# A change to a kernel

A Trainium2 kernel in Tile for eight cores. Each change is traced through the code before it is run; then its result is given, and at the end why.

## The inputs

From the reference program:

~~~python
D_MODEL = 2048
BATCH = 1
SEQ = 256
DEPTH = 1
D_MIX = D_MODEL
D_CONF = D_MIX // 2
D_SC = D_MIX - D_CONF
CONF_KERNEL = 31
SC_KERNEL = 3
D_IN_PROJ = 2 * D_CONF + 3 * D_SC
PEER_HEADS = 8
N_KEYS = 128
N_EXPERTS = N_KEYS * N_KEYS
D_KEY = 256
D_HALF = D_KEY // 2
TOPK_HALF = 16
TOPK = 16
TOKEN_BLOCK = 128
LN_EPS = 1e-5
DEEPNORM_ALPHA = (2.0 * DEPTH) ** 0.25
DEEPNORM_BETA = (8.0 * DEPTH) ** -0.25
kernel_name = 'hybrid_conformer_shortconv_peer_layer'
_drawn_inputs = setup_float32
def setup_float32(seed: int = 0) -> dict:
    key = jax.random.key(0)
    ks = jax.random.split(key, 20)
    f32 = jnp.float32
    L = DEPTH
    def nrm(k, shape, scale):
        return jax.random.normal(k, shape, f32) * scale
    return {
        'x': jax.random.normal(ks[0], (BATCH, SEQ, D_MODEL), f32),
        'w_in': nrm(ks[1], (L, D_MODEL, D_IN_PROJ), D_MODEL ** -0.5),
        'b_in': nrm(ks[2], (L, D_IN_PROJ), 0.02),
        'conf_conv_w': nrm(ks[3], (L, CONF_KERNEL, D_CONF), CONF_KERNEL ** -0.5),
        'conf_conv_b': nrm(ks[4], (L, D_CONF), 0.02),
        'conf_ln_g': 1.0 + nrm(ks[5], (L, D_CONF), 0.02),
        'conf_ln_b': nrm(ks[6], (L, D_CONF), 0.02),
        'sc_conv_w': nrm(ks[7], (L, SC_KERNEL, D_SC), SC_KERNEL ** -0.5),
        'sc_conv_b': nrm(ks[8], (L, D_SC), 0.02),
        'w_out': nrm(ks[9], (L, D_MIX, D_MODEL), D_MIX ** -0.5 * DEEPNORM_BETA),
        'b_out': nrm(ks[10], (L, D_MODEL), 0.02),
        'ln1_g': 1.0 + nrm(ks[11], (L, D_MODEL), 0.02),
        'ln1_b': nrm(ks[12], (L, D_MODEL), 0.02),
        'w_q': nrm(ks[13], (L, D_MODEL, PEER_HEADS * D_KEY), D_MODEL ** -0.5),
        'sub_keys': nrm(ks[14], (L, PEER_HEADS, 2, N_KEYS, D_HALF), D_HALF ** -0.5),
        'peer_u': nrm(ks[15], (L, N_EXPERTS, D_MODEL), D_MODEL ** -0.5),
        'peer_v': nrm(ks[16], (L, N_EXPERTS, D_MODEL), DEEPNORM_BETA),
        'ln2_g': 1.0 + nrm(ks[17], (L, D_MODEL), 0.02),
        'ln2_b': nrm(ks[18], (L, D_MODEL), 0.02),
    }
def setup_float32(seed=0):
    import zlib
    import numpy as np
    out = dict(_drawn_inputs(seed))
    spreads = {}
    factors = {'conf_ln_g': 2.901, 'conf_ln_b': 3.508, 'sc_conv_b': 2.734, 'ln2_g': 2.826, 'ln2_b': 2.842}
    for name, (base, spread) in spreads.items():
        noise = np.random.default_rng([zlib.crc32(name.encode()), seed]).standard_normal(out[name].shape)
        drawn = base * np.exp(spread * noise) if base else spread * noise
        out[name] = __import__('jax').numpy.asarray(drawn.astype(out[name].dtype))
    for name, factor in factors.items():
        out[name] = (out[name] * factor).astype(out[name].dtype)
    return out
def setup_inputs():
    return {k: jnp.asarray(v).astype(jnp.bfloat16) for k, v in setup_float32(0).items()}
~~~

## The kernel

This version passes the check below. Parts that the changes do not touch are left out, as marked.

~~~python
import numpy as np
import ml_dtypes
import concourse.bass as bass
import concourse.tile as tile
from concourse import mybir
BF = mybir.dt.bfloat16
F16 = mybir.dt.float16
F32 = mybir.dt.float32
U32 = mybir.dt.uint32
AF = mybir.ActivationFunctionType
OP = mybir.AluOpType
AX = mybir.AxisListType
GROUPS = [list(range(8))]
ALL = ("core_a", "core_b", "hbm")
ALPHA = 2.0 ** 0.25
EPS = 1e-5
NEG = -3.0e38
def input_shard_spec():
    return {
        "conf_conv_w": (None, None, ALL),
        "conf_conv_b": (None, ALL),
        "sc_conv_w": (None, None, ALL),
        "sc_conv_b": (None, ALL),
        "w_out": (None, None, ALL),
        "b_out": (None, ALL),
        "w_q": (None, None, ALL),
        "sub_keys": (None, ALL, None, None, None),
        "peer_u": (None, ALL, None),
        "peer_v": (None, ALL, None),
    }
def _constants():
    c = np.zeros((128, 128 * 11), np.float32)
    c[:, 0:128] = np.eye(128)
    c[:, 128:256] = np.arange(128)[None, :]
    p = np.arange(128)
    for g in range(8):
        c[p, 256 + g * 128 + g * 16 + p % 16] = 1.0
    c[:, 1280:1408] = 0.125 * ((p[:, None] % 16) == (p[None, :] % 16))
    return c.astype(ml_dtypes.bfloat16)
def kernel(tc, ins, outs):
    nc = tc.nc
    out = outs[0]
    pid = nc.partition_id()
    pidv = nc.vector.partition_id()
    pidg = nc.gpsimd.partition_id()
    const_d = nc.inline_tensor(_constants())
    E = mybir.EngineType
    from contextlib import ExitStack
    with ExitStack() as st:
        per = st.enter_context(tc.sbuf_pool(name="per", bufs=1))
        ust = st.enter_context(tc.sbuf_pool(name="ust", bufs=5))
        utp = st.enter_context(tc.sbuf_pool(name="utp", bufs=16))
        pst = st.enter_context(tc.psum_pool(name="pst", bufs=2))
        psm = st.enter_context(tc.psum_pool(name="psm", bufs=5))
        psf = st.enter_context(tc.psum_pool(name="psf", bufs=1))
        st.enter_context(tc.manual_schedule(engines={E.PE, E.Activation, E.DVE, E.SP, E.Pool}))
        def gate(dma, trigger):
            tc.add_manual_dep(dma.ins, trigger.ins.name, mybir.DependencyInfo(mybir.DependencyClass.Sync, mybir.DependencyReason.DATA), reason="send first")
        cst = per.tile([128, 256], BF, name="cst")
        identb = cst[:, 0:128]
        iota = cst[:, 128:256]
        ident16 = per.tile([128, 128], F16, name="ident16")
        ones16 = per.tile([128, 128], F16, name="ones16")
        comb = per.tile([128, 128], F32, name="comb")
        vec = per.tile([128, 128], BF, name="vec")
        vecb = per.tile([128, 128], BF, name="vecb")
        vecT = per.tile([128, 48], F32, name="vecT")
        vecbT = per.tile([128, 52], F32, name="vecbT")
        keysT = per.tile([128, 2, 128], BF, name="keysT")
        r_mine = [per.tile([128, 258 + 8 * j], F16, name=f"r_mine{j}") for j in range(2)]
        r_all = [per.tile([128, 8, 258 + 8 * j], F16, name=f"r_all{j}") for j in range(2)]
        rt_mine = per.tile([128, 2, 260], F16, name="rt_mine")
        rt_all = per.tile([128, 2, 260], F16, name="rt_all")
        lnb = per.tile([128, 2, 256], F16, name="lnb")
        rstd_r = per.tile([128, 256], F16, name="rstd_r")
        mean_r = per.tile([128, 256], F32, name="mean_r")
        tiny = per.tile([128, 96], F32, name="tiny")
        qT = per.tile([128, 2, 256], F16, name="qT")
        s_sb = per.tile([128, 4, 128], F32, name="s_sb")
        dgp = st.enter_context(tc.sbuf_pool(name="dgp", bufs=2))
        wp = st.enter_context(tc.sbuf_pool(name="wp", bufs=3))
        p1 = tc.sbuf_pool(name="p1", bufs=1)
        ph1 = p1.__enter__()
        x_sb = ph1.tile([128, 2, 2048], BF, name="x_sb")
        xT = ph1.tile([128, 16, 256], BF, name="xT")
        win = ph1.tile([128, 5, 16, 128], BF, name="win")
        wout = ph1.tile([128, 16, 256], BF, name="wout")
        wq = ph1.tile([128, 16, 256], BF, name="wq")
        diag = ph1.tile([128, 34, 128], BF, name="diag")
        glu = ph1.tile([128, 288], F16, name="glu")
        scp = ph1.tile([128, 258], F16, name="scp")
        sg = ph1.tile([128, 256], F32, name="sg")
        cc_sb = ph1.tile([128, 256], F32, name="cc_sb")
        cs_sb = ph1.tile([128, 256], F32, name="cs_sb")
        sq = ph1.tile([128, 2, 256], BF, name="sq")
        a_mine = ph1.tile([128, 264], F16, name="a_mine")
        s_mine = ph1.tile([128, 256], F16, name="s_mine")
        a_all = ph1.tile([128, 8, 264], F16, name="a_all")
        s_all = ph1.tile([128, 8, 256], F16, name="s_all")
        a_n = ph1.tile([128, 8, 256], F16, name="a_n")
        yT = ph1.tile([128, 8, 256], F16, name="yT")
        keys = ph1.tile([128, 2, 128], BF, name="keys")
        r_tmp = ph1.tile([128, 2, 256], F16, name="r_tmp")
        xresg = ph1.tile([128, 2, 256], F32, name="xresg")
        xres = ph1.tile([128, 2, 256], F32, name="xres")
        ones32 = per.tile([128, 128], F32, name="ones32")
        dum = per.tile([128, 8], F32, name="dum")
        x = ins["x"]
        w_in = ins["w_in"]
        win_v = w_in[0].rearrange("(k p) (s c) -> p s k c", p=128, s=5)
        peer_u = ins["peer_u"][0].rearrange("(e p) d -> e p d", p=128)
        peer_v = ins["peer_v"][0].rearrange("(e p) d -> e p d", p=128)
        w_out_v = ins["w_out"][0].rearrange("(k p) c -> p k c", p=128)
        b_in = ins["b_in"][0].rearrange("(s c) -> s c", s=5)
        def load_win(s, lo, hi):
            return nc.sync.dma_start(out=win[:, s, lo:hi], in_=win_v[:, s, lo:hi, bass.ds(pid * 128, 128)])
        nc.vector.memset(ones16[:], 1.0)
        nc.vector.memset(vec[:], 0.0)
        nc.vector.memset(vecb[:], 0.0)
        nc.vector.memset(dum[:], 0.0)
        nc.scalar.dma_start(out=cst[:], in_=const_d[:, 0:256])
        nc.sync.dma_start(out=x_sb[:, 0, :], in_=x[0, 0:128, :])
        nc.sync.dma_start(out=vec[0:5, :], in_=b_in[:, bass.ds(pid * 128, 128)])
        nc.sync.dma_start(out=x_sb[:, 1, :], in_=x[0, 128:256, :])
        nc.scalar.dma_start(out=vec[5:36, :], in_=ins["conf_conv_w"][0])
        nc.scalar.dma_start(out=vec[36:37, :], in_=ins["conf_conv_b"][:, :])
        nc.gpsimd.dma_start(out=vec[37:40, :], in_=ins["sc_conv_w"][0])
        nc.gpsimd.dma_start(out=vec[40:41, :], in_=ins["sc_conv_b"][:, :])
        nc.gpsimd.dma_start(out=vec[41:43, :], in_=ins["b_out"][0].rearrange("(a c) -> a c", c=128))
        load_win(1, 0, 8)
        load_win(1, 8, 16)
        load_win(0, 0, 8)
        load_win(0, 8, 16)
        load_win(3, 0, 16)
        load_win(4, 0, 16)
        load_win(2, 0, 16)
        nc.gpsimd.dma_start(out=vecb[0:8, :], in_=ins["conf_ln_g"][0].rearrange("(a c) -> a c", c=128))
        nc.gpsimd.dma_start(out=vecb[8:16, :], in_=ins["conf_ln_b"][0].rearrange("(a c) -> a c", c=128))
        nc.gpsimd.dma_start(out=vecb[16:32, :], in_=ins["ln1_g"][0].rearrange("(a c) -> a c", c=128))
        nc.gpsimd.dma_start(out=vecb[32:48, :], in_=ins["ln1_b"][0].rearrange("(a c) -> a c", c=128))
        ln1_own = bass.ds(pid * 2, 2)
        nc.gpsimd.dma_start(out=vecb[48:50, :], in_=ins["ln1_g"][0].rearrange("(a c) -> a c", c=128)[ln1_own, :])
        nc.gpsimd.dma_start(out=vecb[50:52, :], in_=ins["ln1_b"][0].rearrange("(a c) -> a c", c=128)[ln1_own, :])
        nc.gpsimd.dma_start(out=keys[:], in_=ins["sub_keys"][0, 0].rearrange("h n c -> n h c"))
        nc.scalar.activation(dum[:, 0:1], dum[:, 1:2], AF.Sigmoid)
        nc.vector.tensor_copy(ident16[:], identb)
        mhalf = per.tile([128, 2], F32, name="mhalf")
        nc.vector.memset(mhalf[:], -0.5)
        nc.vector.memset(ones32[:], 1.0)
        ebase = per.tile([128, 16], F32, name="ebase")
        nc.vector.memset(ebase[:], float(np.e))
        nc.vector.memset(glu[:, 0:30], 0.0)
        nc.vector.memset(scp[:, 0:2], 0.0)
        pw = psf.tile([128, 128], F32, name="pr")
        def warm(n):
            for _ in range(n):
                nc.tensor.matmul(pw[:], lhsT=ones16[:], rhs=ones16[:], start=True, stop=True)
        warm(28)
        def x_transpose(tt, h):
            pt = pst.tile([128, 8, 128], BF, name="pt")
            for k in range(8):
                nc.tensor.transpose(pt[:, k], x_sb[:, tt, (h * 8 + k) * 128:(h * 8 + k + 1) * 128], identb)
            dst = xT[:, h * 8:(h + 1) * 8, tt * 128:(tt + 1) * 128]
            if h == 0:
                nc.vector.tensor_copy(dst, pt[:])
            else:
                nc.scalar.copy(dst, pt[:])
        x_transpose(0, 0)
        x_transpose(0, 1)
        x_transpose(1, 0)
        x_transpose(1, 1)
        pv = pst.tile([128, 128], BF, name="pt")
        nc.tensor.transpose(pv[:], vec[:], identb)
        nc.vector.tensor_copy(vecT[:], pv[:, 0:48])
        def col(i):
            return vecT[:, i:i + 1]
        def colb(i):
            return vecbT[:, i:i + 1]
        for k in range(31):
            if k < 26:
                nc.vector.tensor_scalar(diag[:, k], identb, col(5 + k), None, OP.mult)
            else:
                nc.scalar.activation(diag[:, k], identb, AF.Copy, scale=col(5 + k))
        hp = {}
        def in_proj(s, lo=0, hi=16):
            if lo == 0:
                hp[s] = psm.tile([128, 256], F32, name="mm")
            for k in range(lo, hi):
                nc.tensor.matmul(hp[s][:], lhsT=win[:, s, k, :], rhs=xT[:, k, :], start=(k == 0), stop=(k == 15))
        in_proj(1)
        nc.scalar.activation(sg[:], hp[1][:], AF.Sigmoid, bias=col(1))
        in_proj(0)
        nc.vector.scalar_tensor_tensor(glu[:, 30:286], hp[0][:], col(0), sg[:], OP.add, OP.mult)
        nc.scalar.activation(dum[:, 0:1], dum[:, 1:2], AF.Silu)
        for k in range(3):
            nc.vector.tensor_scalar(diag[:, 31 + k], identb, col(37 + k), None, OP.mult)
        for j in range(2):
            nc.vector.tensor_scalar(
                xres[:, j], xT[:, bass.ds(pidv * 2 + j, 1), :].rearrange("p a t -> p (a t)"), ALPHA, col(41 + j), OP.mult, OP.add
            )
        pc = psm.tile([128, 256], F32, name="mm")
        for k in range(31):
            nc.tensor.matmul(pc[:], lhsT=diag[:, k], rhs=glu[:, k:k + 256], start=(k == 0), stop=(k == 30))
        nc.scalar.activation(sq[:, 0], pc[:], AF.Square, bias=col(36))
        nc.vector.tensor_scalar(a_mine[:, 0:256], pc[:], col(36), None, OP.add)
        def send_stats(dst, v_list, q_list, n):
            ps = psm.tile([128, 4], F32, name="mm")
            m = len(v_list)
            for tt in range(2):
                for o, lst in ((0, v_list), (2, q_list)):
                    for j in range(m):
                        nc.tensor.matmul(ps[:, o + tt:o + tt + 1], lhsT=lst[j][:, tt * 128:(tt + 1) * 128], rhs=ones16[:, 0:1], start=(j == 0), stop=(j == m - 1))
            d32 = dst.bitcast(F32)
            nc.vector.tensor_scalar(d32[:, 0:2], ps[:, 0:2], 1.0 / n, None, OP.mult)
            nc.scalar.activation(d32[:, 2:4], ps[:, 2:4], AF.Copy, bias=EPS / 8, scale=1.0 / n)
        in_proj(3, 0, 4)
        send_stats(a_mine[:, 256:264], [a_mine[:, 0:256]], [sq[:, 0]], 1024)
        def bcast(cc, i, dst, src):
            return cc.remote_dma_broadcast_einops(dst[:].bitcast(U32), src[:].bitcast(U32), remote_sem=cc.sems[i], repeat="R p f -> S p R f")
        def ln_stats(every, off, base):
            t = tiny[:, base:base + 16]
            nc.vector.tensor_reduce(t[:, 0:4], every[:, :, off:off + 8].bitcast(F32).rearrange("p r s -> p s r"), AX.X, OP.add)
            for tt in range(2):
                nc.vector.scalar_tensor_tensor(t[:, 4 + tt:5 + tt], t[:, tt:tt + 1], t[:, tt:tt + 1], t[:, 2 + tt:3 + tt], OP.mult, OP.subtract)
            nc.vector.tensor_scalar(t[:, 4:6], t[:, 4:6], -1.0, EPS, OP.mult, OP.max)
            nc.gpsimd.tensor_tensor(t[:, 8:10], t[:, 4:6], mhalf[:], OP.pow)
        def diag_rows(dst, v, f32=False):
            dg = dgp.tile([128, 2, 128], F32 if f32 else F16, name="dg32" if f32 else "dg")
            one = ones32 if f32 else ones16
            for j in range(2):
                nc.vector.tensor_scalar(dg[:, j], ident16[:], v[:, j:j + 1], None, OP.mult)
            ps = psm.tile([128, 256], F32, name="mm")
            nc.tensor.matmul(ps[:], lhsT=one[:], rhs=dg[:].rearrange("p a b -> p (a b)"), start=True, stop=True)
            nc.scalar.copy(dst, ps[:])
        def ln_rows():
            t = tiny[:, 0:16]
            nc.vector.tensor_tensor(t[:, 10:12], t[:, 0:2], t[:, 8:10], OP.mult)
            diag_rows(lnb[:, 0, :], t[:, 8:10])
            diag_rows(lnb[:, 1, :], t[:, 10:12])
        un = {}
        def load_u(et):
            un[et] = ust.tile([128, 2048], BF, name="un")
            return nc.sync.dma_start(out=un[et][:], in_=peer_u[et])
        with tc.collective(replica_groups=GROUPS, shared_outs=[a_all[:], s_all[:]], sems=2) as cc:
            inc_a = bcast(cc, 0, a_all, a_mine)
            trig_a = cc.last_trigger
            gate(nc.sync.dma_start(out=wout[:, 8:16], in_=w_out_v[:, 8:16]), trig_a)
            nc.sync.dma_start(out=wout[:, 0:8], in_=w_out_v[:, 0:8])
            load_u(0)
            cc.wait_inc(cc.sems[0], inc_a, acquire=[a_all[:]])
            in_proj(3, 4, 16)
            pv2 = pst.tile([128, 128], BF, name="pt")
            nc.tensor.transpose(pv2[:], vecb[:], identb)
            nc.vector.tensor_copy(vecbT[:], pv2[:, 0:52])
            pk = pst.tile([128, 2, 128], BF, name="pt")
            for h in range(2):
                nc.tensor.transpose(pk[:, h], keys[:, h], identb)
            nc.vector.tensor_copy(keysT[:], pk[:])
            nc.scalar.activation(cc_sb[:], hp[3][:], AF.Identity, bias=col(3))
            in_proj(4)
            ln_stats(a_all, 256, 0)
            nc.vector.scalar_tensor_tensor(scp[:, 2:258], hp[4][:], col(4), cc_sb[:], OP.add, OP.mult)
            in_proj(2, 0, 6)
            ln_rows()
            in_proj(2, 6, 16)
            pc2 = psm.tile([128, 256], F32, name="mm")
            for k in range(3):
                nc.tensor.matmul(pc2[:], lhsT=diag[:, 31 + k], rhs=scp[:, k:k + 256], start=(k == 0), stop=(k == 2))
            for j in range(2):
                nc.gpsimd.tensor_scalar(xresg[:, j], xres[:, j], colb(48 + j), None, OP.mult)
                nc.gpsimd.tensor_copy(r_mine[j][:, 256:257], colb(48 + j))
                nc.gpsimd.tensor_copy(r_mine[j][:, 257:258], colb(50 + j))
            po = [psm.tile([128, 256], F32, name="mm") for _ in range(2)]
            def conf(hh):
                s8 = slice(hh * 2, hh * 2 + 2)
                nc.vector.tensor_tensor(a_n[:, s8], a_all[:, s8, 0:256], lnb[:, 0:1, :].to_broadcast([128, 2, 256]), OP.mult)
                nc.vector.tensor_tensor(a_n[:, s8], a_n[:, s8], lnb[:, 1:2, :].to_broadcast([128, 2, 256]), OP.subtract)
                if hh % 2 == 0:
                    for j in range(hh * 2, hh * 2 + 2):
                        nc.scalar.activation(yT[:, j], a_n[:, j], AF.Silu, bias=colb(8 + j), scale=colb(j))
                else:
                    for j in range(hh * 2, hh * 2 + 2):
                        nc.vector.tensor_scalar(a_n[:, j], a_n[:, j], colb(j), colb(8 + j), OP.mult, OP.add)
                    nc.scalar.activation(yT[:, s8], a_n[:, s8], AF.Silu)
                for k in range(hh * 2, hh * 2 + 2):
                    for j in range(2):
                        nc.tensor.matmul(po[j][:], lhsT=wout[:, k, j * 128:(j + 1) * 128], rhs=yT[:, k, :], start=(k == 0), stop=False)
            warm(6)
            conf(0)
            nc.scalar.activation(cs_sb[:], pc2[:], AF.Identity, bias=col(40))
            nc.vector.scalar_tensor_tensor(s_mine[:], hp[2][:], col(2), cs_sb[:], OP.add, OP.mult)
            inc_s = bcast(cc, 1, s_all, s_mine)
            trig_s = cc.last_trigger
            conf(1)
            cc.wait_inc(cc.sems[1], inc_s, acquire=[s_all[:]])
        UT = {}
        def transpose_u(et, engines):
            UT[et] = utp.tile([128, 16, 128], BF, name="ut")
            for h in range(2):
                pt = pst.tile([128, 8, 128], BF, name="pt")
                for k in range(8):
                    nc.tensor.transpose(pt[:, k], un[et][:, (h * 8 + k) * 128:(h * 8 + k + 1) * 128], identb)
                dst = UT[et][:, h * 8:(h + 1) * 8, :]
                if engines[h] == "v":
                    nc.vector.tensor_copy(dst, pt[:])
                else:
                    nc.scalar.copy(dst, pt[:])
        gate(load_u(1), trig_s)
        load_u(2)
        load_u(3)
        conf(2)
        conf(3)
        pst_ = psm.tile([128, 4], F32, name="mm")
        with tc.collective(replica_groups=GROUPS, shared_outs=[r_all[0][:], r_all[1][:]], sems=2) as cc:
            incs = []
            for j in range(2):
                for k in range(8):
                    nc.tensor.matmul(po[j][:], lhsT=wout[:, 8 + k, j * 128:(j + 1) * 128], rhs=s_all[:, k, :], start=False, stop=(k == 7))
            for j in range(2):
                if j == 0:
                    nc.vector.scalar_tensor_tensor(r_mine[j][:, 0:256], po[j][:], colb(48 + j), xresg[:, j], OP.mult, OP.add)
                nc.vector.tensor_tensor(r_tmp[:, j], po[j][:], xres[:, j], OP.add)
                nc.scalar.activation(sq[:, j], r_tmp[:, j], AF.Square)
                if j == 1:
                    nc.vector.scalar_tensor_tensor(r_mine[j][:, 0:256], po[j][:], colb(48 + j), xresg[:, j], OP.mult, OP.add)
                else:
                    incs.append(bcast(cc, j, r_all[j], r_mine[j]))
            send_stats(r_mine[1][:, 258:266], [r_tmp[:, 0], r_tmp[:, 1]], [sq[:, 0], sq[:, 1]], 2048)
            incs.append(bcast(cc, 1, r_all[1], r_mine[1]))
            trig_r = cc.last_trigger
            for j in range(2):
                cc.wait_inc(cc.sems[j], incs[j], acquire=[r_all[j][:]])
        gate(nc.sync.dma_start(out=wq[:], in_=ins["w_q"][0].rearrange("(k p) c -> p k c", p=128)), trig_r)
        load_u(4)
        nc.scalar.activation(dum[:, 0:1], dum[:, 1:2], AF.Gelu)
        prt = psf.tile([128, 2, 256], F16, name="pr")
        for tt in range(2):
            for j in range(2):
                nc.tensor.transpose(prt[:, tt, j * 128:(j + 1) * 128], r_tmp[:, j, tt * 128:(tt + 1) * 128], ident16[:])
        nc.scalar.copy(rt_mine[:, :, 0:256], prt[:])
        transpose_u(0, "vv")
        transpose_u(1, "av")
        transpose_u(2, "vv")
        ln_stats(r_all[1], 258, 16)
        transpose_u(3, "aa")
        mr = rt_mine[:, :, 256:260].bitcast(F32)
        def rk(k):
            return r_all[k % 2][:, k // 2, 0:258]
        def raw(lhs):
            ps = psm.tile([128, 258], F32, name="mm")
            for k in list(range(0, 16, 2)) + list(range(1, 16, 2)):
                nc.tensor.matmul(ps[:], lhsT=lhs(k), rhs=rk(k), start=(k == 0), stop=(k == 15))
            return ps
        gel = per.tile([128, 16, 256], F16, name="gel")
        last = {}
        def normed(ps):
            w = wp.tile([128, 256], F16, name="w")
            nc.vector.scalar_tensor_tensor(w[:], mean_r[:], ps[:, 256:257], ps[:, 0:256], OP.mult, OP.subtract)
            b = wp.tile([128, 1], F32, name="b")
            nc.vector.tensor_copy(b[:], ps[:, 257:258])
            nc.vector.tensor_tensor(w[:], w[:], rstd_r[:], OP.mult)
            return w, b[:]
        def expert_norm(et):
            w, bias = normed(pA.pop(et))
            last[et] = nc.scalar.activation(gel[:, et], w[:], AF.Gelu, bias=bias, scale=-1.0)
# ... lines 366 to 372 left out
        with tc.collective(replica_groups=GROUPS, shared_outs=[rt_all[:]], sems=1) as cc:
            inc = cc.remote_dma_broadcast_einops(
                rt_all[:].rearrange("p t f -> p (t f)").bitcast(U32), rt_mine[:].rearrange("p t f -> p (t f)").bitcast(U32),
                remote_sem=cc.sems[0], rearrange="R (S a) f -> S (R a) f")
            cc.wait_inc(cc.sems[0], inc, acquire=[rt_all[:]])
        expert_norm(0)
        expert_norm(1)
# ... lines 380 to 390 left out
        selm = p2.tile([128, 1152], BF, name="selm")
        g1 = p2.tile([128, 256], BF, name="g1")
        b1 = p2.tile([128, 256], BF, name="b1")
        g2 = p2.tile([128, 256], BF, name="g2")
        b2 = p2.tile([128, 256], BF, name="b2")
        for et in range(7, 11):
            load_u(et)
        for dst, src in ((g1, "ln1_g"), (b1, "ln1_b"), (g2, "ln2_g"), (b2, "ln2_b")):
# ... lines 399 to 401 left out
        pss = psm.tile([128, 4, 128], F32, name="mm")
        for tt in range(2):
# ... lines 404 to 407 left out
        top = p2.tile([128, 4, 16], F32, name="top")
        idx = p2.tile([128, 4, 16], U32, name="idx")
        rep = p2.tile([128, 2, 128], F32, name="rep")
        cand = p2.tile([128, 256], F32, name="cand")
        crep = p2.tile([128, 256], F32, name="crep")
        ctop = p2.tile([128, 2, 16], F32, name="ctop")
        cidx = p2.tile([128, 2, 16], U32, name="cidx")
        ge = p2.tile([128, 2, 16], F32, name="ge")
        sel = [p2.tile([128, 48], F16, name=f"sel{t}") for t in range(2)]
        selr = [p2.tile([16, 8, 48], F16, name=f"selr{t}") for t in range(2)]
        selc = p2.tile([16, 2, 3, 128], F16, name="selc")
        selT = [p2.tile([128, 3, 16], F32, name=f"selT{t}") for t in range(2)]
        ab = p2.tile([128, 2, 2, 16], U32, name="ab")
        abf = p2.tile([128, 2, 2, 16], F16, name="abf")
        idf = p2.tile([128, 4, 16], F16, name="idf")
        oh = p2.tile([128, 2, 16, 16], F16, name="oh")
        gsend = [p2.tile([128, 8, 16, 16], F16, name=f"gsend{t}") for t in range(2)]
        grecv = [p2.tile([128, 8, 16, 16], F16, name=f"grecv{t}") for t in range(2)]
        STEP = 1000.0
        zres = [p2.tile([128, 256], F16, name=f"zres{t}") for t in range(2)]
        def own_tokens():
            zt = p2.tile([128, 256], F32, name="zt")
            for tt in range(2):
                st2 = rt_all[:, tt, 256:260].bitcast(F32)
                nc.gpsimd.tensor_scalar(zt[:], rt_all[:, tt, 0:256], st2[:, 0:1], st2[:, 1:2], OP.subtract, OP.mult)
                nc.gpsimd.tensor_tensor(zt[:], zt[:], g1[:], OP.mult)
                nc.gpsimd.tensor_tensor(zt[:], zt[:], b1[:], OP.add)
                nc.gpsimd.tensor_scalar(zres[tt][:], zt[:], ALPHA, None, OP.mult)
        def top16(vals, tv, ti, scratch, cost):
            nc.vector.max(tv[:, 0:8], vals)
            yield cost
            nc.vector.max_index(ti[:, 0:8], tv[:, 0:8], vals)
            yield cost
            nc.vector.match_replace(scratch, tv[:, 0:8], vals, NEG)
            yield cost
            nc.vector.max(tv[:, 8:16], scratch)
            yield cost
            nc.vector.max_index(ti[:, 8:16], tv[:, 8:16], scratch)
            yield cost
        def topk(tt):
# ... lines 448 to 478 left out
            with tc.collective(replica_groups=GROUPS, shared_outs=[selr[tt][:]], sems=1) as cc:
                inc = cc.remote_dma_broadcast_einops(selr[tt][:], sel[tt][:], remote_sem=cc.sems[0], rearrange="R (S a) c -> S a R c")
                cc.wait_inc(cc.sems[0], inc, acquire=[selr[tt][:]])
            yield 0.5
        vts = {}
        def load_v(et, after):
            if et < 6:
                vts[et] = vst.tile([128, 2048], BF, name="vt")
            else:
                vts[et] = utp.tile([128, 2048], BF, name="vt2", tag="ut")
            gate(nc.sync.dma_start(out=vts[et][:], in_=peer_v[et]), last[after])
# ... lines 490 to 492 left out
        def flush():
            for f in deferred:
                f()
            deferred.clear()
        def pump(budget):
            for gen in background:
                while budget > 0:
                    c = next(gen, None)
                    if c is None or c == STEP:
                        break
                    budget -= c
        KS = list(range(0, 16, 2)) + list(range(1, 16, 2))
        def experts(et, budget):
            ps = psm.tile([128, 258], F32, name="mm")
            for n, k in enumerate(KS):
                nc.tensor.matmul(ps[:], lhsT=UT[et][:, k], rhs=rk(k), start=(n == 0), stop=(n == 15))
                if n == 7:
                    flush()
                    if et > 2:
                        expert_norm(et - 1)
                    pump(budget)
            pA[et] = ps
            flush()
            pump(budget)
        def step(et, budget=1.05):
            if et + 3 < 16:
                transpose_u(et + 3, "aa")
                if et + 8 < 16:
                    load_u(et + 8)
            experts(et, budget)
            for _ in range(vplan[et]):
                load_v(vnext[0], et - 2)
                vnext[0] += 1
        def selections(tt):
            nc.vector.tensor_copy(selc[:, tt].rearrange("p c (r k) -> p c r k", r=8), selr[tt][:].rearrange("p r (c k) -> p c r k", c=3))
            yield 0.2
            pq = psm.tile([128, 3, 16], F16, name="mm")
            def later():
                for c in range(3):
                    nc.tensor.transpose(pq[:, c], selc[:, tt, c], ident16[0:16, 0:16])
            deferred.append(later)
            yield STEP
            yield STEP
            nc.vector.tensor_copy(selT[tt][:], pq[:])
            yield 0.2
        def onehots(tt, q4):
            pairs = []
            for u in range(4):
                t = q4 * 4 + u
                e1 = ohp.tile([128, 128], F16, name="e1")
                e2 = ohp.tile([128, 128], F16, name="e2")
# ... lines 544 to 546 left out
            def later():
                ps = psm.tile([128, 4, 128], F32, name="mm")
                for u, (e1, e2) in enumerate(pairs):
                    nc.tensor.matmul(ps[:, u], lhsT=e2[:], rhs=e1[:], start=True, stop=True)
                nc.scalar.copy(
                    gsend[tt][:, :, :, q4 * 4:(q4 + 1) * 4].rearrange("p s i t -> p (s i) t"),
                    ps[:].rearrange("p t i -> p i t"))
            deferred.append(later)
            yield 1.4
        def chain(tt):
            yield from topk(tt)
            if tt == 0:
                own_tokens()
                for _ in range(3):
                    yield STEP
            while tt == 1 and hold[0]:
                yield STEP
            yield from selections(tt)
            for q4 in range(4):
                yield from onehots(tt, q4)
            deferred.append(lambda: g_exchange(tt))
        def g_exchange(tt):
            with tc.collective(replica_groups=GROUPS, shared_outs=[grecv[tt][:]], sems=1) as cc:
                inc = cc.remote_dma_broadcast_einops(
                    grecv[tt][:].rearrange("p r i t -> p r (i t)"), gsend[tt][:].rearrange("p r i t -> p r (i t)"),
                    remote_sem=cc.sems[0], rearrange="R p S f -> S p R f")
                cc.wait_inc(cc.sems[0], inc, acquire=[grecv[tt][:]])
        coef = gel
        def coefs(tt, lo, hi):
            for et in range(lo, hi):
                v = coef[:, et, tt * 128:(tt + 1) * 128].rearrange("p (r a) -> p r a", r=8)
                nc.vector.tensor_tensor(v, v, grecv[tt][:, :, et, :], OP.mult)
# ... lines 579 to 587 left out
        def residual(tt):
            nc.tensor.matmul(pfs[tt][:], lhsT=ident16[:], rhs=zres[tt][:], start=False, stop=False, skip_group_check=True)
        frs = {}
        def second(tt, c):
            ps = psm.tile([128, 512], F32, name="mm")
            for et in range(16):
                nc.tensor.matmul(ps[:], lhsT=coef[:, et, tt * 128:(tt + 1) * 128], rhs=vts[et][:, c * 512:(c + 1) * 512], start=(et == 0), stop=(et == 15))
            fs = p2r.tile([128, 512], F16, name="fs")
            fr = p2r.tile([128, 512], F16, name="fr")
            nc.scalar.copy(fs[:], ps[:])
            with tc.collective(replica_groups=GROUPS, shared_outs=[fr[:]], sems=1) as cc:
                inc = cc.remote_dma_broadcast_einops(fr[:], fs[:], remote_sem=cc.sems[0], rearrange="R (S a) f -> S (R a) f")
                cc.wait_inc(cc.sems[0], inc, acquire=[fr[:]])
            frs[tt, c] = fr
        def collect(tt, c):
            if c == 0:
                pfs[tt] = (psf if tt == 0 else psm).tile([128, 256], F32, name="pr" if tt == 0 else "mm")
            for h in range(2):
                g = 2 * c + h
                nc.tensor.matmul(pfs[tt][:], lhsT=selm[:, g * 128:(g + 1) * 128], rhs=frs[tt, c][:, h * 256:(h + 1) * 256], start=(g == 0), stop=(g == 7),
                                 skip_group_check=True)
        def final_stats(tt):
            pf = pfs[tt]
            t = tiny[:, 40 + tt * 16:56 + tt * 16]
            bs, mv = t[:, 0:6], t[:, 6:8]
            nc.vector.bn_stats(bs, pf[:])
            nc.vector.bn_aggr(mv, bs)
            nc.vector.scalar_tensor_tensor(mv[:, 1:2], mv[:, 0:1], mv[:, 0:1], mv[:, 1:2], OP.mult, OP.add)
        def final_norm(tt):
# ... lines 617 to 619 left out
            pcmb = psm.tile([128, 2], F32, name="mm")
# ... lines 621 to 627 left out
            z = p2.tile([128, 256], F32, name=f"z{tt}")
            nc.vector.scalar_tensor_tensor(z[:], pf[:], cm[:, 0:1], g2[:], OP.subtract, OP.mult)
            zo = p2.tile([128, 256], BF, name=f"zo{tt}")
            nc.vector.scalar_tensor_tensor(zo[:], z[:], rs, b2[:], OP.mult, OP.add)
            zall = p2.tile([128, 2048], BF, name=f"zall{tt}")
            with tc.collective(replica_groups=GROUPS, shared_outs=[zall[:]], sems=1) as cc:
                inc = cc.remote_dma_broadcast_einops(
                    zall[:].bitcast(U32), zo[:].bitcast(U32), remote_sem=cc.sems[0], repeat="R (c a) f -> S (R a) (c f)", sizes={"a": 16})
                cc.wait_inc(cc.sems[0], inc, acquire=[zall[:]])
            for h, eng in ((0, nc.sync), (1, nc.scalar)):
                eng.dma_start(out=out[0, tt * 128 + h * 64:tt * 128 + h * 64 + 64, :], in_=zall[h * 64:h * 64 + 64])
# ... lines 639 to 653 left out
        for _ in range(8):
# ... lines 655 to 673 left out
~~~

## The check

Each version is built for the chip and then run in the instruction-level simulator with its race detector on. The run must end, and the outputs must be finite and agree with the reference within bounds. A version can fail by a data race, a semaphore race, a deadlock, NaN or inf, wrong values, a read of memory that it has not written, or a refusal by the build. The simulator fills memory that was never written with NaN and refuses most reads of bytes that still belong to an earlier tile. Tile gives a tile its slot at its first write; tiles of one tag take their slots in the order in which the code first writes them, while other ready work may be reordered; a deadlock over slots is found when the kernel is built.

## Change 1, to the kernel above

~~~diff
--- before.py
+++ after.py
@@ -3,6 +3,8 @@
 import concourse.bass as bass
 import concourse.tile as tile
 from concourse import mybir
+from concourse.libnrt import PhysicalAddress
+from concourse.replica_groups import get_dma_mask_from_physical, logical_to_physical_core_id
 BF = mybir.dt.bfloat16
 F16 = mybir.dt.float16
 F32 = mybir.dt.float32
@@ -17,6 +19,7 @@
 NEG = -3.0e38
 def input_shard_spec():
     return {
+        "w_in": (None, "hbm", None),
         "conf_conv_w": (None, None, ALL),
         "conf_conv_b": (None, ALL),
         "sc_conv_w": (None, None, ALL),
@@ -42,7 +45,7 @@
     out = outs[0]
     pid = nc.partition_id()
     pidv = nc.vector.partition_id()
-    pidg = nc.gpsimd.partition_id()
+    pidt = nc.tensor.partition_id()
     const_d = nc.inline_tensor(_constants())
     E = mybir.EngineType
     from contextlib import ExitStack
@@ -81,9 +84,12 @@
         wp = st.enter_context(tc.sbuf_pool(name="wp", bufs=3))
         p1 = tc.sbuf_pool(name="p1", bufs=1)
         ph1 = p1.__enter__()
-        x_sb = ph1.tile([128, 2, 2048], BF, name="x_sb")
-        xT = ph1.tile([128, 16, 256], BF, name="xT")
-        win = ph1.tile([128, 5, 16, 128], BF, name="win")
+        x_sb = ph1.tile([128, 2, 1024], BF, name="x_sb")
+        x_own = ph1.tile([128, 2, 256], BF, name="x_own")
+        xT = ph1.tile([128, 8, 256], BF, name="xT")
+        win = ph1.tile([128, 5, 8, 256], BF, name="win")
+        part = ph1.tile([128, 5, 256], F16, name="part")
+        part_in = ph1.tile([128, 5, 256], F16, name="part_in")
         wout = ph1.tile([128, 16, 256], BF, name="wout")
         wq = ph1.tile([128, 16, 256], BF, name="wq")
         diag = ph1.tile([128, 34, 128], BF, name="diag")
@@ -112,28 +118,26 @@
         peer_v = ins["peer_v"][0].rearrange("(e p) d -> e p d", p=128)
         w_out_v = ins["w_out"][0].rearrange("(k p) c -> p k c", p=128)
         b_in = ins["b_in"][0].rearrange("(s c) -> s c", s=5)
-        def load_win(s, lo, hi):
-            return nc.sync.dma_start(out=win[:, s, lo:hi], in_=win_v[:, s, lo:hi, bass.ds(pid * 128, 128)])
+        def load_win(s, lo=0, hi=8):
+            return nc.sync.dma_start(out=win[:, s, lo:hi], in_=win_v[:, s, lo:hi, bass.ds((pid // 2) * 256, 256)])
+        x_half = bass.ds((pid % 2) * 1024, 1024)
         nc.vector.memset(ones16[:], 1.0)
         nc.vector.memset(vec[:], 0.0)
         nc.vector.memset(vecb[:], 0.0)
         nc.vector.memset(dum[:], 0.0)
         nc.scalar.dma_start(out=cst[:], in_=const_d[:, 0:256])
-        nc.sync.dma_start(out=x_sb[:, 0, :], in_=x[0, 0:128, :])
-        nc.sync.dma_start(out=vec[0:5, :], in_=b_in[:, bass.ds(pid * 128, 128)])
-        nc.sync.dma_start(out=x_sb[:, 1, :], in_=x[0, 128:256, :])
+        nc.sync.dma_start(out=x_sb[:, 0, :], in_=x[0, 0:128, x_half])
+        nc.sync.dma_start(out=x_sb[:, 1, :], in_=x[0, 128:256, x_half])
         nc.scalar.dma_start(out=vec[5:36, :], in_=ins["conf_conv_w"][0])
         nc.scalar.dma_start(out=vec[36:37, :], in_=ins["conf_conv_b"][:, :])
         nc.gpsimd.dma_start(out=vec[37:40, :], in_=ins["sc_conv_w"][0])
         nc.gpsimd.dma_start(out=vec[40:41, :], in_=ins["sc_conv_b"][:, :])
         nc.gpsimd.dma_start(out=vec[41:43, :], in_=ins["b_out"][0].rearrange("(a c) -> a c", c=128))
-        load_win(1, 0, 8)
-        load_win(1, 8, 16)
-        load_win(0, 0, 8)
-        load_win(0, 8, 16)
-        load_win(3, 0, 16)
-        load_win(4, 0, 16)
-        load_win(2, 0, 16)
+        load_win(1, 0, 4)
+        load_win(1, 4, 8)
+        load_win(0)
+        nc.sync.dma_start(out=vec[0:5, :], in_=b_in[:, bass.ds(pid * 128, 128)])
+        load_win(3)
         nc.gpsimd.dma_start(out=vecb[0:8, :], in_=ins["conf_ln_g"][0].rearrange("(a c) -> a c", c=128))
         nc.gpsimd.dma_start(out=vecb[8:16, :], in_=ins["conf_ln_b"][0].rearrange("(a c) -> a c", c=128))
         nc.gpsimd.dma_start(out=vecb[16:32, :], in_=ins["ln1_g"][0].rearrange("(a c) -> a c", c=128))
@@ -156,19 +160,15 @@
             for _ in range(n):
                 nc.tensor.matmul(pw[:], lhsT=ones16[:], rhs=ones16[:], start=True, stop=True)
         warm(28)
-        def x_transpose(tt, h):
+        def x_transpose(tt):
             pt = pst.tile([128, 8, 128], BF, name="pt")
             for k in range(8):
-                nc.tensor.transpose(pt[:, k], x_sb[:, tt, (h * 8 + k) * 128:(h * 8 + k + 1) * 128], identb)
-            dst = xT[:, h * 8:(h + 1) * 8, tt * 128:(tt + 1) * 128]
-            if h == 0:
-                nc.vector.tensor_copy(dst, pt[:])
-            else:
-                nc.scalar.copy(dst, pt[:])
-        x_transpose(0, 0)
-        x_transpose(0, 1)
-        x_transpose(1, 0)
-        x_transpose(1, 1)
+                nc.tensor.transpose(pt[:, k], x_sb[:, tt, k * 128:(k + 1) * 128], identb)
+            dst = xT[:, :, tt * 128:(tt + 1) * 128]
+            nc.vector.tensor_copy(dst[:, 0:4], pt[:, 0:4])
+            nc.scalar.copy(dst[:, 4:8], pt[:, 4:8])
+        x_transpose(0)
+        x_transpose(1)
         pv = pst.tile([128, 128], BF, name="pt")
         nc.tensor.transpose(pv[:], vec[:], identb)
         nc.vector.tensor_copy(vecT[:], pv[:, 0:48])
@@ -182,23 +182,48 @@
             else:
                 nc.scalar.activation(diag[:, k], identb, AF.Copy, scale=col(5 + k))
         hp = {}
-        def in_proj(s, lo=0, hi=16):
-            if lo == 0:
-                hp[s] = psm.tile([128, 256], F32, name="mm")
-            for k in range(lo, hi):
-                nc.tensor.matmul(hp[s][:], lhsT=win[:, s, k, :], rhs=xT[:, k, :], start=(k == 0), stop=(k == 15))
-        in_proj(1)
-        nc.scalar.activation(sg[:], hp[1][:], AF.Sigmoid, bias=col(1))
-        in_proj(0)
-        nc.vector.scalar_tensor_tensor(glu[:, 30:286], hp[0][:], col(0), sg[:], OP.add, OP.mult)
+        def in_proj(s, peer):
+            if peer:
+                hp[s] = psm.tile([128, 2, 256], F32, name="mm")
+            off = ((pidt + 1) % 2) * 128 if peer else (pidt % 2) * 128
+            o = hp[s][:, 0 if peer else 1]
+            for k in range(8):
+                nc.tensor.matmul(o, lhsT=win[:, s, k, bass.ds(off, 128)], rhs=xT[:, k, :], start=(k == 0), stop=peer and k == 7)
+        def in_join(s):
+            nc.tensor.matmul(hp[s][:, 1], lhsT=ident16[:], rhs=part_in[:, s], start=False, stop=True)
+        def own(s):
+            return hp[s][:, 1]
+        front = tc.collective(replica_groups=GROUPS, shared_outs=[part_in[:], a_all[:], s_all[:]], sems=5)
+        cc = front.__enter__()
+        def send_parts(i, lo, hi):
+            for arm in tc.SwitchCoreId([E.Pool], n=128):
+                phys = logical_to_physical_core_id(arm.logical ^ 1, 0)
+                to = PhysicalAddress.from_phys(phys, node_id=0)
+                cc.remote_dma(
+                    part_in[:, lo:hi], part[:, lo:hi], remote_sem=cc.sems[i], pid=to.pnc, routing_id=to.rid,
+                    dma_engine_mask=get_dma_mask_from_physical(arm.pa.phys, phys))
+            cc.wait_inc(cc.sems[i], 16, acquire=[part_in[:, lo:hi]])
+        in_proj(1, True)
+        nc.scalar.copy(part[:, 1], hp[1][:, 0])
+        send_parts(0, 1, 2)
+        in_proj(0, True)
+        nc.scalar.copy(part[:, 0], hp[0][:, 0])
+        send_parts(1, 0, 1)
+        load_win(4)
+        load_win(2)
+        nc.sync.dma_start(out=x_own[:], in_=x[0, :, bass.ds(pid * 256, 256)].rearrange("(a p) c -> p a c", p=128))
+        nc.sync.dma_start(out=wout[:, 8:16], in_=w_out_v[:, 8:16])
+        nc.sync.dma_start(out=wout[:, 0:8], in_=w_out_v[:, 0:8])
+        in_proj(1, False)
+        in_join(1)
+        nc.scalar.activation(sg[:], own(1), AF.Sigmoid, bias=col(1))
+        in_proj(0, False)
+        in_join(0)
+        nc.vector.scalar_tensor_tensor(glu[:, 30:286], own(0), col(0), sg[:], OP.add, OP.mult)
         nc.scalar.activation(dum[:, 0:1], dum[:, 1:2], AF.Silu)
         for k in range(3):
             nc.vector.tensor_scalar(diag[:, 31 + k], identb, col(37 + k), None, OP.mult)
-        for j in range(2):
-            nc.vector.tensor_scalar(
-                xres[:, j], xT[:, bass.ds(pidv * 2 + j, 1), :].rearrange("p a t -> p (a t)"), ALPHA, col(41 + j), OP.mult, OP.add
-            )
-        pc = psm.tile([128, 256], F32, name="mm")
+        pc = psf.tile([128, 256], F32, name="pr")
         for k in range(31):
             nc.tensor.matmul(pc[:], lhsT=diag[:, k], rhs=glu[:, k:k + 256], start=(k == 0), stop=(k == 30))
         nc.scalar.activation(sq[:, 0], pc[:], AF.Square, bias=col(36))
@@ -213,8 +238,10 @@
             d32 = dst.bitcast(F32)
             nc.vector.tensor_scalar(d32[:, 0:2], ps[:, 0:2], 1.0 / n, None, OP.mult)
             nc.scalar.activation(d32[:, 2:4], ps[:, 2:4], AF.Copy, bias=EPS / 8, scale=1.0 / n)
-        in_proj(3, 0, 4)
-        send_stats(a_mine[:, 256:264], [a_mine[:, 0:256]], [sq[:, 0]], 1024)
+        for s in (3, 4, 2):
+            in_proj(s, True)
+            if s == 3:
+                send_stats(a_mine[:, 256:264], [a_mine[:, 0:256]], [sq[:, 0]], 1024)
         def bcast(cc, i, dst, src):
             return cc.remote_dma_broadcast_einops(dst[:].bitcast(U32), src[:].bitcast(U32), remote_sem=cc.sems[i], repeat="R p f -> S p R f")
         def ln_stats(every, off, base):
@@ -241,58 +268,65 @@
         def load_u(et):
             un[et] = ust.tile([128, 2048], BF, name="un")
             return nc.sync.dma_start(out=un[et][:], in_=peer_u[et])
-        with tc.collective(replica_groups=GROUPS, shared_outs=[a_all[:], s_all[:]], sems=2) as cc:
-            inc_a = bcast(cc, 0, a_all, a_mine)
-            trig_a = cc.last_trigger
-            gate(nc.sync.dma_start(out=wout[:, 8:16], in_=w_out_v[:, 8:16]), trig_a)
-            nc.sync.dma_start(out=wout[:, 0:8], in_=w_out_v[:, 0:8])
-            load_u(0)
-            cc.wait_inc(cc.sems[0], inc_a, acquire=[a_all[:]])
-            in_proj(3, 4, 16)
-            pv2 = pst.tile([128, 128], BF, name="pt")
-            nc.tensor.transpose(pv2[:], vecb[:], identb)
-            nc.vector.tensor_copy(vecbT[:], pv2[:, 0:52])
-            pk = pst.tile([128, 2, 128], BF, name="pt")
-            for h in range(2):
-                nc.tensor.transpose(pk[:, h], keys[:, h], identb)
-            nc.vector.tensor_copy(keysT[:], pk[:])
-            nc.scalar.activation(cc_sb[:], hp[3][:], AF.Identity, bias=col(3))
-            in_proj(4)
-            ln_stats(a_all, 256, 0)
-            nc.vector.scalar_tensor_tensor(scp[:, 2:258], hp[4][:], col(4), cc_sb[:], OP.add, OP.mult)
-            in_proj(2, 0, 6)
-            ln_rows()
-            in_proj(2, 6, 16)
-            pc2 = psm.tile([128, 256], F32, name="mm")
-            for k in range(3):
-                nc.tensor.matmul(pc2[:], lhsT=diag[:, 31 + k], rhs=scp[:, k:k + 256], start=(k == 0), stop=(k == 2))
-            for j in range(2):
-                nc.gpsimd.tensor_scalar(xresg[:, j], xres[:, j], colb(48 + j), None, OP.mult)
-                nc.gpsimd.tensor_copy(r_mine[j][:, 256:257], colb(48 + j))
-                nc.gpsimd.tensor_copy(r_mine[j][:, 257:258], colb(50 + j))
-            po = [psm.tile([128, 256], F32, name="mm") for _ in range(2)]
-            def conf(hh):
-                s8 = slice(hh * 2, hh * 2 + 2)
-                nc.vector.tensor_tensor(a_n[:, s8], a_all[:, s8, 0:256], lnb[:, 0:1, :].to_broadcast([128, 2, 256]), OP.mult)
-                nc.vector.tensor_tensor(a_n[:, s8], a_n[:, s8], lnb[:, 1:2, :].to_broadcast([128, 2, 256]), OP.subtract)
-                if hh % 2 == 0:
-                    for j in range(hh * 2, hh * 2 + 2):
-                        nc.scalar.activation(yT[:, j], a_n[:, j], AF.Silu, bias=colb(8 + j), scale=colb(j))
-                else:
-                    for j in range(hh * 2, hh * 2 + 2):
-                        nc.vector.tensor_scalar(a_n[:, j], a_n[:, j], colb(j), colb(8 + j), OP.mult, OP.add)
-                    nc.scalar.activation(yT[:, s8], a_n[:, s8], AF.Silu)
-                for k in range(hh * 2, hh * 2 + 2):
-                    for j in range(2):
-                        nc.tensor.matmul(po[j][:], lhsT=wout[:, k, j * 128:(j + 1) * 128], rhs=yT[:, k, :], start=(k == 0), stop=False)
-            warm(6)
-            conf(0)
-            nc.scalar.activation(cs_sb[:], pc2[:], AF.Identity, bias=col(40))
-            nc.vector.scalar_tensor_tensor(s_mine[:], hp[2][:], col(2), cs_sb[:], OP.add, OP.mult)
-            inc_s = bcast(cc, 1, s_all, s_mine)
-            trig_s = cc.last_trigger
-            conf(1)
-            cc.wait_inc(cc.sems[1], inc_s, acquire=[s_all[:]])
+        inc_a = bcast(cc, 3, a_all, a_mine)
+        trig_a = cc.last_trigger
+        for n, s in enumerate((3, 4, 2)):
+            (nc.scalar.copy if n != 1 else nc.vector.tensor_copy)(part[:, s], hp[s][:, 0])
+        send_parts(2, 2, 5)
+        load_u(0)
+        cc.wait_inc(cc.sems[3], inc_a, acquire=[a_all[:]])
+        for s in (3, 4, 2):
+            in_proj(s, False)
+        pv2 = pst.tile([128, 128], BF, name="pt")
+        nc.tensor.transpose(pv2[:], vecb[:], identb)
+        nc.vector.tensor_copy(vecbT[:], pv2[:, 0:52])
+        pk = pst.tile([128, 2, 128], BF, name="pt")
+        for h in range(2):
+            nc.tensor.transpose(pk[:, h], keys[:, h], identb)
+        nc.vector.tensor_copy(keysT[:], pk[:])
+        px = pst.tile([128, 2, 256], BF, name="pt")
+        for j in range(2):
+            for tt in range(2):
+                nc.tensor.transpose(px[:, j, tt * 128:(tt + 1) * 128], x_own[:, tt, j * 128:(j + 1) * 128], identb)
+        for j in range(2):
+            nc.vector.tensor_scalar(xres[:, j], px[:, j], ALPHA, col(41 + j), OP.mult, OP.add)
+        for s in (3, 4, 2):
+            in_join(s)
+        nc.scalar.activation(cc_sb[:], own(3), AF.Identity, bias=col(3))
+        nc.vector.scalar_tensor_tensor(scp[:, 2:258], own(4), col(4), cc_sb[:], OP.add, OP.mult)
+        ln_stats(a_all, 256, 0)
+        ln_rows()
+        pc2 = psm.tile([128, 256], F32, name="mm")
+        for k in range(3):
+            nc.tensor.matmul(pc2[:], lhsT=diag[:, 31 + k], rhs=scp[:, k:k + 256], start=(k == 0), stop=(k == 2))
+        for j in range(2):
+            nc.gpsimd.tensor_scalar(xresg[:, j], xres[:, j], colb(48 + j), None, OP.mult)
+            nc.gpsimd.tensor_copy(r_mine[j][:, 256:257], colb(48 + j))
+            nc.gpsimd.tensor_copy(r_mine[j][:, 257:258], colb(50 + j))
+        po = [psm.tile([128, 256], F32, name="mm") for _ in range(2)]
+        def conf(hh):
+            s8 = slice(hh * 2, hh * 2 + 2)
+            nc.vector.tensor_tensor(a_n[:, s8], a_all[:, s8, 0:256], lnb[:, 0:1, :].to_broadcast([128, 2, 256]), OP.mult)
+            nc.vector.tensor_tensor(a_n[:, s8], a_n[:, s8], lnb[:, 1:2, :].to_broadcast([128, 2, 256]), OP.subtract)
+            if hh % 2 == 0:
+                for j in range(hh * 2, hh * 2 + 2):
+                    nc.scalar.activation(yT[:, j], a_n[:, j], AF.Silu, bias=colb(8 + j), scale=colb(j))
+            else:
+                for j in range(hh * 2, hh * 2 + 2):
+                    nc.vector.tensor_scalar(a_n[:, j], a_n[:, j], colb(j), colb(8 + j), OP.mult, OP.add)
+                nc.scalar.activation(yT[:, s8], a_n[:, s8], AF.Silu)
+            for k in range(hh * 2, hh * 2 + 2):
+                for j in range(2):
+                    nc.tensor.matmul(po[j][:], lhsT=wout[:, k, j * 128:(j + 1) * 128], rhs=yT[:, k, :], start=(k == 0), stop=False)
+        warm(6)
+        conf(0)
+        nc.scalar.activation(cs_sb[:], pc2[:], AF.Identity, bias=col(40))
+        nc.vector.scalar_tensor_tensor(s_mine[:], own(2), col(2), cs_sb[:], OP.add, OP.mult)
+        inc_s = bcast(cc, 4, s_all, s_mine)
+        trig_s = cc.last_trigger
+        conf(1)
+        cc.wait_inc(cc.sems[4], inc_s, acquire=[s_all[:]])
+        front.__exit__(None, None, None)
         UT = {}
         def transpose_u(et, engines):
             UT[et] = utp.tile([128, 16, 128], BF, name="ut")
~~~

### Trace

**Step 1. The hunks.**
- Imports: `PhysicalAddress`, `get_dma_mask_from_physical`, `logical_to_physical_core_id`.
- Spec: `w_in` is split along its rows on `"hbm"`.
- Ids: `pidg` goes, `pidt` on TensorE comes.
- SBUF: `x_sb`, `xT` halve; `win` is `[128, 5, 8, 256]`; `x_own`, `part`, `part_in` are new.
- Loads: `x_half`, pair columns of `w_in`, later `b_in` rows.
- `x_transpose(tt)`: one `pt` tile, two engines copy it out.
- `in_proj(s, peer)`: `hp[s]` is `[128, 2, 256]` F32 in `psm`; `in_join` adds the neighbour's partial sum.
- `front` collective opens earlier, five semaphores; `send_parts` uses sems 0 to 2, the broadcasts 3 and 4.
- `pc` moves from `psm` tag `mm` to `psf` tag `pr`.
- The `with` block is flattened; `xres` now comes from `px`, a `pst` tile; `front.__exit__` ends it.

**Step 2. Shapes and columns.** With 1024 rows, `"(k p) (s c) -> p s k c"` gives k = 8, c = 1024. For pid 5, `(pid // 2) * 256` is 512, covering columns 512 to 767; its own columns start at 5·128 = 640, which is offset 128 = `(pidt % 2) * 128`. The peer offset is `((pidt + 1) % 2) * 128` = 0, column 512, the slice of core 4. For pid 0 the offsets are 0 and 128. `x_half` for pid 5 starts at 1024, which fits the row shard if `"hbm"` follows the low bit of the id. The architecture page of the Trainium skill pairs NC0+NC1, NC2+NC3 on one HBM stack, which agrees.

**Step 3. Space.** `win` is 5·16·128·2 = 20480 bytes before and 5·8·256·2 = 20480 after. `x_sb` and `xT` lose 4096 each; `x_own` adds 1024, `part` and `part_in` 2560 each. The net is −2048 bytes per partition. PSUM stays at 2 + 5 + 1 = 8 banks, because `hp[s]` is 2·256·4 = 2048 bytes.

**Step 4. Do two groups in one bank damage each other?** `in_proj(1, True)` writes columns 0 to 255, start at k = 0, stop at k = 7. Then `nc.scalar.copy(part[:, 1], hp[1][:, 0])` reads it. `in_proj(1, False)` starts in columns 256 to 511; that start clears the whole bank's written bits but no data, as the PSUM page of the Trainium skill states, and the peer half gets no further accumulation. k = 1..7 add, and `in_join` with `start=False` adds `part_in`. No other start falls in that bank between. For s = 3, 4, 2 the own groups stay open together, but in three different banks. This is sound.

**Step 5. New operands.** `part_in` and `ident16` are both F16 in SBUF; the join is an identity product. `px` is 1024 bytes of BF, written by transposes of even runs and read by VectorE, which may read any dtype from PSUM. `pt` is read by VectorE and ScalarE in one bank; Tile orders same-bank accesses of two engines within a tensor. `xres` uses `col(41 + j)`, written by the earlier `vecT` copy. The `b_in` load into `vec[0:5]` stands before the transpose of `vec`, after its memset.

**Step 6. `send_parts`.** Each `part[:, s]` is written by a copy before its send, and `cc.wait_inc(cc.sems[i], 16, acquire=...)` precedes the joins. Each of the three sends has its own semaphore. The partner `arm.logical ^ 1` matches the peer columns. The Trainium skill does not say how `SwitchCoreId` lowers, so this remains an open risk rather than a finding.

**Step 7. `psm` slots.** First writes in order: `hp[1]`, `hp[0]`, `hp[3]`, the stats `ps`, `hp[4]` fill five slots. `hp[2]` is sixth; `hp[1]` has its last reader in the Sigmoid, earlier in the code. The two row tiles of `ln_rows` follow the last readers of `hp[0]`, `hp[3]`, the stats and `hp[4]`. Then `pc2`, `po[0]`, `po[1]` and the still live `hp[2]` are four. At most five are needed from a free pool, so this tag works.

**Step 8. `psf` slots, tag `pr`, one buffer.** What was in that slot before `pc`? `pw = psf.tile([128, 128], F32, name="pr")`, written by `warm(28)`. Now `pc = psf.tile([128, 256], F32, name="pr")` asks for the same slot at its first write, the k = 0 convolution matmul. A tile's release depends on all of its accessors. Are all accessors of `pw` before `pc`? `warm` closes over `pw` and writes `pw[:]`; `warm(6)` is called just before `conf(0)`, well after `pc`. Nothing printed rebinds `pw` between them. So the release of `pw` depends on the six later matmuls.

**Step 9. Can `warm(6)` run first?** TensorE is in `manual_schedule(engines={E.PE, ...})`, so its code order is kept: `warm(28)`, transposes, projections, the 31 matmuls into `pc`, the stats, the other projections, `ln_rows`, `pc2`, `warm(6)`. MATMULs start and complete in program order per the TensorE page of the Trainium skill. Hence matmul k = 0 into `pc` waits for the release of `pw`; the release waits for `warm(6)`; `warm(6)` stands behind `pc` on the same queue. That is a cycle.

Reordering would not clearly save it either: `ln_rows` ahead of `warm(6)` needs `a_all`, which needs `a_mine`, which reads `pc`.

**Step 10. Why was the old order free of this?** The old `pc` took an `mm` slot. The next `pr` tile was `prt`, after the residual collective, hence after `warm(6)`; `pw` was finished by then. The move of `pc` puts a second `pr` tile inside the lifetime of `pw`. `prt` is now third and does not matter.

**Step 11. Remaining places.** The removed `gate(..., trig_a)` only delayed the `wout` load and the `nc.sync` loads behind it; the matmuls still depend on the load itself. `trig_s` is still set before `gate(load_u(1), trig_s)`. `pidg` has no printed use; left-out lines, `final_norm`, `onehots` and `topk` among them, could use it, and nothing is concluded from that.

**Step 12. Weighing.** The arithmetic, the accumulation bits and the `mm` slots hold up. The fault in steps 8 and 9 does not depend on timing: one `pr` slot, an owner with a later write, and a successor ahead of that write on the same in-order engine. It should show while slots are assigned, before any number is computed. If instead the builder released `pw` early, the later write would be a use of a tile that no longer owns its bytes; that is the less likely form. The forecast is a deadlock over the `pr` slot, found at the build.

Verdict before the run: it deadlocks (chance of passing: 5 in 100).

### Result

The version deadlocked.

~~~text
concourse.bass_interp.DeadlockException: Deadlock detected!
Tile pr_613 (needed by I-614, InstMatmult from kernel.py::228) is waiting for a slot of tag 'pr' (without tag= or offset=, a tile's tag is its name) of pool 'psf' (bufs=1); all of that tag's slots are held by pr_216.
If the tiles on a line above must be live at the same time, raise bufs= for their tag or give some of them another tag.
Core 0, ins I-615, InstMatmult from kernel.py::228 deadlocked waiting for instruction I-614, InstMatmult from kernel.py::228 to start in instruction I-615
Core 0, ins I-616, InstMatmult from kernel.py::228 deadlocked waiting for instruction I-615, InstMatmult from kernel.py::228 to start in instruction I-616
Core 0, ins I-624, InstMatmult from kernel.py::228 deadlocked waiting for instruction I-623, InstMatmult from kernels/tile_own_7
~~~

## Trying a fix

Steps 8 and 9 found it. `pr_613`, needed by I-614, is `pc` at its first convolution matmul; `pr_216` is `pw`, held in `psf` with bufs=1 because `warm(6)` writes it later. The repair must end that lifetime before `pc`. The message is cut in its last line.

~~~diff
--- before.py
+++ after.py
@@ -156,6 +156,6 @@
         nc.vector.memset(glu[:, 0:30], 0.0)
         nc.vector.memset(scp[:, 0:2], 0.0)
-        pw = psf.tile([128, 128], F32, name="pr")
         def warm(n):
+            pw = psf.tile([128, 128], F32, name="pr")
             for _ in range(n):
                 nc.tensor.matmul(pw[:], lhsT=ones16[:], rhs=ones16[:], start=True, stop=True)
~~~

Each `warm` call now takes its own `pr` tile, so the slot passes from `warm(28)` to `pc`, then `warm(6)`, then `prt`. The readers of `pc`, the Square and the write of `a_mine`, precede `warm(6)` in code, so no cycle is left. PSUM stays at eight banks. The five `mm` slots recount as sufficient. The risk is a fault the deadlock hid, above all in `send_parts`: its routing, its increment of 16, or the order of its remote writes. Chance of passing: 77 in 100.

The patched version passed the check.

The run confirms that the `pr` cycle is gone and that nothing else in the change fails the check, `send_parts` included; the patched version was not run on a chip. The patch cures the fault. It keeps the whole of the change. `warm(6)` now waits for `pc`'s readers, and that adds no new wait on TensorE: the `send_stats` matmuls ahead of it on that engine already read `sq` and `a_mine`, which those readers write. Ending `pw`'s lifetime before `pc` was not the only possible repair, as the text before the patch has it: `pc` in an `mm` slot again would also break this cycle, but that was not run.

## Why change 1 failed

A tile gives up its slot only after its last accessor, and an engine in `manual_schedule` keeps its written order; the first rule is the language's release rule, the second comes from the code. Before the change, `pc` took an `mm` slot of `psm`, and the next `pr` tile, `prt`, came after `warm(6)`.

On a chip. The build stops while the instructions are being ordered, so no program exists and nothing reaches a chip.

The trace in hindsight. The forecast was right. Steps 8 and 9 decided it, and step 10 names what protected the old order. One side remark is false, the last paragraph of step 9: `warm(6)` reads only `ones16` and writes only `pw`, so it does not depend on `ln_rows` or on `a_all`, and only the kept order of TensorE puts it behind `pc`. The forecast did not rest on that remark. The recount agrees: a net −2048 bytes, 8 banks, five `mm` slots at most.

Step 6 left `SwitchCoreId` open, and step 2 held only if `"hbm"` follows the low bit of the id; the patched version keeps both, so the check accepts them. Step 11's doubt about `pidg` in left-out lines is settled the same way, since the patched version still has no `pidg`.

To carry over. When a tile moves to another pool and tag, list every tile of that tag with its last accessor in the code; if every slot of the tag is held by a tile that still has an accessor behind the new tile's first write, on the same in-order engine or through a dependence, the two wait for each other. A helper that closes over an older tile and is called again later is such an accessor, and with `bufs=1` one such tile is enough.
